# A change to a kernel

A Trainium2 kernel in Tile for eight cores. Each change is traced through the code before it is run; then its result is given, and at the end why.

## The inputs

From the reference program:

~~~python
D_MODEL = 1024
BATCH = 1
SEQ = 512
DEPTH = 2
HEAD_DIM = 64
SB_HEADS = 8
SB_WIDTH = SB_HEADS * HEAD_DIM
CONV_CH = 512
CONV_WIDTH = 3
ATT_HEADS = 16
KV_HEADS = 4
GQA_REP = ATT_HEADS // KV_HEADS
ATT_WIDTH = ATT_HEADS * HEAD_DIM
KV_WIDTH = KV_HEADS * HEAD_DIM
IDX_HEADS = 8
IDX_DIM = 64
TOPK_MAX = 256
REL_BUCKETS = 32
REL_MAX_DIST = 128
FFN_HIDDEN = ((-(-8 * D_MODEL // 3) + 255) // 256) * 256
QBLOCK = 128
EPS = 1e-6
N_EVEN = (DEPTH + 1) // 2
N_ODD = DEPTH // 2
EVEN_IN = 3 * SB_WIDTH + 3 * CONV_CH
ODD_IN = ATT_WIDTH + 2 * KV_WIDTH + IDX_HEADS * IDX_DIM + IDX_DIM + IDX_HEADS
kernel_name = "hybrid_stickbreak_shortconv_dsa_block"
_drawn_inputs = setup_float32
def setup_float32(seed: int = 0) -> dict:
    key = jax.random.key(0)
    ks = jax.random.split(key, 14)
    f32 = jnp.float32
    nrm = lambda k, shape, fan_in: jax.random.normal(k, shape, f32) * fan_in ** -0.5
    return {
        'x': jax.random.normal(ks[0], (BATCH, SEQ, D_MODEL), f32),
        'norm_mix': 1.0 + 0.01 * jax.random.normal(ks[1], (DEPTH, D_MODEL), f32),
        'norm_ffn': 1.0 + 0.01 * jax.random.normal(ks[2], (DEPTH, D_MODEL), f32),
        'ev_w_in': nrm(ks[3], (N_EVEN, D_MODEL, EVEN_IN), D_MODEL),
        'ev_conv_w': nrm(ks[4], (N_EVEN, CONV_WIDTH, CONV_CH), CONV_WIDTH),
        'ev_w_out': nrm(ks[5], (N_EVEN, SB_WIDTH + CONV_CH, D_MODEL), SB_WIDTH + CONV_CH),
        'od_w_in': nrm(ks[6], (N_ODD, D_MODEL, ODD_IN), D_MODEL),
        'od_q_gain': 1.0 + 0.01 * jax.random.normal(ks[7], (N_ODD, HEAD_DIM), f32),
        'od_k_gain': 1.0 + 0.01 * jax.random.normal(ks[8], (N_ODD, HEAD_DIM), f32),
        'od_w_out': nrm(ks[9], (N_ODD, ATT_WIDTH, D_MODEL), ATT_WIDTH),
        'rel_bias': 0.5 * jax.random.normal(ks[10], (REL_BUCKETS, ATT_HEADS), f32),
        'ffn_w_gate': nrm(ks[11], (DEPTH, D_MODEL, FFN_HIDDEN), D_MODEL),
        'ffn_w_up': nrm(ks[12], (DEPTH, D_MODEL, FFN_HIDDEN), D_MODEL),
        'ffn_w_down': nrm(ks[13], (DEPTH, FFN_HIDDEN, D_MODEL), FFN_HIDDEN),
    }
def setup_float32(seed=0):
    import zlib
    import numpy as np
    out = dict(_drawn_inputs(seed))
    spreads = {}
    factors = {'norm_mix': 3.191,
     'norm_ffn': 12.887,
     'od_q_gain': 48.44,
     'od_k_gain': 54.881,
     'rel_bias': 8.0}
    for name, (base, spread) in spreads.items():
        noise = np.random.default_rng([zlib.crc32(name.encode()), seed]).standard_normal(out[name].shape)
        drawn = base * np.exp(spread * noise) if base else spread * noise
        out[name] = __import__('jax').numpy.asarray(drawn.astype(out[name].dtype))
    for name, factor in factors.items():
        out[name] = (out[name] * factor).astype(out[name].dtype)
    return out
def setup_inputs():
    return {k: jnp.asarray(v).astype(jnp.bfloat16) for k, v in setup_float32(0).items()}
~~~

## The kernel

This version passes the check below. Parts that the changes do not touch are left out, as marked.

~~~python
import math
import numpy as np
import ml_dtypes
from contextlib import ExitStack
import concourse.bass as bass
from concourse import mybir
AF = mybir.ActivationFunctionType
ALU = mybir.AluOpType
AX = mybir.AxisListType
BF = mybir.dt.bfloat16
F16 = mybir.dt.float16
F32 = mybir.dt.float32
G = [list(range(8))]
CORE = ("core_a", "core_b", "hbm")
NEG = -1.0e30
EPS = 1e-6
ROUNDS = 7
# ... lines 18 to 31 left out
def _consts():
    i = np.arange(128)
    same = (i[:, None] % 64) == (i[None, :] % 64)
    block = ((i[:, None] // 64) == (i[None, :] // 64))
    ones = np.ones((128, 128))
    anti = ((i[:, None] // 16) == (i[None, :] // 16)) * ((i[:, None] % 16) + (i[None, :] % 16) == 15)
    pairT = np.zeros((128, 128))
    pairT[:64] = same[:64]
    tri = -8.0 * (i[:, None] >= i[None, :])
    cmask = np.where(i[:, None] < i[None, :], 0.0, NEG)
    pairn = same * np.where(i[None, :] < 64, 1.0, -1.0)
    sel = np.zeros((128, 4, 8, 16))
    for c in range(4):
        for f in range(16):
            sel[16 * c + f, c, :, f] = NEG
    cols = [tri, -8.0 * ones, cmask, ones, block, anti, pairT, same, pairn, sel.reshape(128, 512)]
    return np.concatenate(cols, 1).astype(ml_dtypes.bfloat16)
def _constsf():
    i = np.arange(128)
# ... lines 51 to 63 stand in the diff
    x = ins["x"]
    ident_d = nc.inline_tensor(np.eye(128).astype(ml_dtypes.bfloat16), name="ident_c")
    cst_d = nc.inline_tensor(_consts(), name="cst")
    cstf_d = nc.inline_tensor(_constsf(), name="cstf")
    q_i = np.arange(512)
    causal_d = nc.inline_tensor(np.where(q_i[None, :] <= q_i[:, None], 0.0, NEG).astype(ml_dtypes.bfloat16), name="causal")
    onehot = np.zeros((32, 512), np.float32)
    onehot[_bucket_of(511 - q_i), q_i] = 1.0
    onehot_d = nc.inline_tensor(onehot.astype(ml_dtypes.bfloat16), name="onehot")
    es = ExitStack()
    with es:
        W = es.enter_context(tc.sbuf_pool(name="w", bufs=1))
        A = es.enter_context(tc.sbuf_pool(name="a", bufs=1))
        P = es.enter_context(tc.psum_pool(name="p", bufs=1))
        D = es.enter_context(tc.tile_pool(name="d", bufs=1, space=bass.MemoryType.DRAM))
        pid = nc.sync.partition_id()
        def ps(tag, shape=None, dt=F32):
            return P.tile(shape or [128, 512], dt, name="ps_" + tag, tag=tag)
        def sb(name, shape, dt=BF, tag=None):
            return A.tile(shape, dt, name=name, tag=tag or name)
        pin = tc.keep_in_program_order
# ... lines 85 to 94 left out
        xn = [A.tile([128, 1024], BF, name=f"xn{i}", tag=f"og{i}") for i in range(4)]
        ident_t = W.tile([128, 128], BF, name="ident")
        nc.scalar.dma_start(out=ident_t[:], in_=ident_d[:, :])
        ident = ident_t[:]
        gsrc = W.tile([32, 128], BF, name="gsrc")
        nc.scalar.dma_start(out=gsrc[0:16, :], in_=ins["norm_mix"].rearrange("l (k p) -> (l k) p", p=128))
        nc.scalar.dma_start(out=gsrc[16:32, :], in_=ins["norm_ffn"].rearrange("l (k p) -> (l k) p", p=128))
        for t in range(4):
            nc.sync.dma_start(out=xn[t][:], in_=x[0, t * 128:(t + 1) * 128, :])
        w0 = W.tile([128, 8, 6, 64], BF, name="w0")
        win = ins["ev_w_in"]
        for slot, sec in ((0, 0), (1, 3), (2, 1), (3, 4), (5, 2), (4, 5)):
            nc.sync.dma_start(
                out=w0[:, :, slot, :],
                in_=win[0, :, bass.ds(pid * 64 + sec * 512, 64)].rearrange("(k p) c -> p k c", p=128))
        C = W.tile([128, 1664], BF, name="C")
        nc.sync.dma_start(out=C[:, 0:384], in_=cst_d[:, 0:384])
# ... lines 112 to 118 stand in the diff
        nc.sync.dma_start(out=C[:, 384:1664], in_=cst_d[:, 384:1664])
        wo0 = W.tile([128, 8, 1024], BF, name="wo0", tag="wo")
        for hf in range(2):
            for q4 in range(4):
                nc.sync.dma_start(out=wo0[hf * 64:(hf + 1) * 64, 2 * q4:2 * q4 + 2, :],
                                  in_=ins["ev_w_out"][0, hf * 512 + q4 * 128:hf * 512 + (q4 + 1) * 128, :].rearrange("(c p) n -> p c n", p=64))
        wg = W.tile([128, 8, 384], BF, name="wg")
        wu = W.tile([128, 8, 384], BF, name="wu")
        wd = W.tile([128, 3, 1024], BF, name="wd")
# ... lines 128 to 130 left out
        def load_up(l):
            for k in range(4):
                for t_, nm in ((wg, "ffn_w_gate"), (wu, "ffn_w_up")):
                    nc.sync.dma_start(out=t_[:, 2 * k:2 * k + 2, 0:352], in_=ins[nm][l, k * 256:(k + 1) * 256, :].rearrange("(k p) c -> p k c", p=128))
        def load_down(l):
            for k in range(2):
# ... lines 137 to 147 stand in the diff
        gate_d = D.tile([8, 64], BF, name="gate_d")
        def after(n, ap):
            g = nc.sync.dma_start(out=gate_d[n:n + 1, 0:16], in_=ap)
            return tc.issue_after(g.ins)
        epsb = W.tile([128, 1], F32, name="epsb")
        nc.vector.memset(epsb[:], EPS)
        warm = W.tile([128, 512], BF, name="warm")
        nc.vector.memset(warm[:], 0.0)
        def warmup(n, lhsT=None, rhs=None, tag="t1"):
# ... lines 157 to 163 stand in the diff
        xs = [A.tile([128, 1024], BF, name=f"xs{t}", tag=f"hall{t}") for t in range(4)]
        ptb = [ps("z%d" % k, [128, 2, 512], BF) for k in range(4)]
# ... lines 166 to 172 stand in the diff
            nc.scalar.activation(lnv[:, t:t + 1], ss[:, t:t + 1], AF.Ln, bias=epsb[:], scale=1.0 / 1024)
            nc.scalar.activation(rs[:, t:t + 1], lnv[:, t:t + 1], AF.Exp, scale=-0.5)
            nc.vector.tensor_scalar_mul(xs[t][:], xn[t][:], rs[:, t:t + 1])
            for kt in range(8):
                nc.tensor.transpose(ptb[kt // 2][:, kt % 2, t * 128:(t + 1) * 128], xs[t][:, kt * 128:(kt + 1) * 128], ident)
        tc.keep_in_program_order(nc.scalar.preload_act_table(AF.Softplus))
# ... lines 179 to 185 stand in the diff
                nc.scalar.activation(xT[:, kt, :], ptb[kt // 2][:, kt % 2, :], AF.Copy, scale=gT[:, kt:kt + 1])
            else:
                nc.vector.tensor_scalar_mul(xT[:, kt, :], ptb[kt // 2][:, kt % 2, :], gT[:, kt:kt + 1])
        pA, pB, pC = ps("b0"), ps("b1"), ps("t0")
        for pp, sl, pr in ((pA, slice(0, 2), slice(0, 128)), (pB, slice(2, 4), slice(0, 128))):
            for kt in range(8):
                nc.tensor.matmul(pp[pr, :], w0[:, kt, sl, :], xT[:, kt, :], start=kt == 0, stop=kt == 7)
# ... lines 193 to 213 stand in the diff
            for b2 in range(b, 4):
                off = (b2 - b) * 128
                nc.tensor.matmul(z[:, off:], tri if b2 == b else m8, spt[b2][:], start=False, stop=b2 == 3, skip_group_check=True)
        pV = ps("t1", [128, 4, 64])
        for t in range(4):
            for kt in range(8):
                nc.tensor.matmul(pV[:, t, :], xT[:, kt, t * 128:(t + 1) * 128], w0[:, kt, 5, :], start=kt == 0, stop=kt == 7)
        nc.vector.tensor_copy(vS0[:], pV[:])
        pO = ps("b0", [64, 512])
# ... lines 223 to 227 left out
        cat = A.tile([128, 512], BF, name="cat")
# ... lines 229 to 231 left out
        h_ = slice(64, 128)
        nc.vector.tensor_copy(cwf[h_], cw[h_])
        nc.vector.tensor_tensor(out=gg[h_], in0=BT[h_], in1=pC[h_, :], op=ALU.mult)
        nc.vector.tensor_scalar_mul(yy[h_], gg[h_], cwf[h_, 2:3])
        nc.vector.scalar_tensor_tensor(out=yy[h_, 1:512], in0=gg[h_, 0:511], scalar=cwf[h_, 1:2], in1=yy[h_, 1:512], op0=ALU.mult, op1=ALU.add)
        nc.vector.scalar_tensor_tensor(out=yy[h_, 2:512], in0=gg[h_, 0:510], scalar=cwf[h_, 0:1], in1=yy[h_, 2:512], op0=ALU.mult, op1=ALU.add)
        own = lambda ap: ap.rearrange("p (c s f) -> p c s f", c=4, s=8)
        cat4 = cat[:].rearrange("p (s c f) -> p c s f", s=8, c=4)
# ... lines 240 to 245 stand in the diff
        xoT = A.tile([128, 8, 64], BF, name="xoT")
        nc.vector.tensor_copy(xoT[:], pxo[:])
        catR = A.tile([128, 8, 64], BF, name="catR")
        coll(catR[:], cat[:].rearrange("p (s f) -> p s f", s=8), rearrange="R p S f -> S p R f")
        with after(0, catR[0:1, 0, 0:16]):
            load_down(0)
# ... lines 252 to 263 stand in the diff
                self.pn = ps("t1", [128, 64])
                self.xg = sb("xg", [128, 8, 64], F32)
                self.sq = sb("sq", [128, 8, 64], BF)
            def feed(self, xt, kts=(0, 8), rows=(0, 64)):
# ... lines 268 to 274 stand in the diff
                l_ = sb("nl", [128, 64], F32)
                self.r = sb("nr", [128, 64], F32)
                nc.scalar.activation(l_[:], self.pn[:], AF.Ln, bias=epsb[:], scale=1.0 / 1024)
                nc.scalar.activation(self.r[:], l_[:], AF.Exp, scale=-0.5)
            def apply(self, h, kts=(0, 8), rows=(0, 64)):
                (a, b), (c, d) = kts, rows
                nc.vector.tensor_tensor(out=h, in0=self.xg[:, a:b, c:d],
                                        in1=self.r[:, c:d].unsqueeze(1).to_broadcast([128, b - a, d - c]), op=ALU.mult)
        def out_proj(w_, a_, tags, xres, xout, nm):
            for hf in range(2):
                po = ps(tags[hf], [128, 4, 64])
                cs = (4 * hf, 4 * hf + 4)
                for ct in range(*cs):
                    for c in range(8):
                        nc.tensor.matmul(po[:, ct - cs[0], :], w_[:, c, ct * 128:(ct + 1) * 128], a_[:, c, :], start=c == 0, stop=c == 7)
                nc.vector.tensor_tensor(out=xout[:, cs[0]:cs[1], :], in0=po[:], in1=xres[:, cs[0]:cs[1], :], op=ALU.add)
                nm.feed(xout, kts=cs)
        x1 = A.tile([128, 8, 64], F32, name="x1")
        nm = Norm(16, "h0")
        out_proj(wo0, catR, ("b0", "b1"), xoT, x1, nm)
        RC = ((0, 16), (16, 32), (32, 48), (48, 64))
# ... lines 296 to 301 stand in the diff
                h = A.tile([128, 8, b - a], BF, name=f"hs{l}_{i}", tag=f"hs{i}")
                nm.apply(h[:], rows=(a, b))
                hs.append(h)
                halls.append(A.tile([128, 8, 8 * (b - a)], BF, name=f"hall{l}_{i}", tag=f"hall{i}"))
            with tc.collective(replica_groups=G, shared_outs=[t[:] for t in halls] + outs_, sems=NR + sems) as cc:
# ... lines 307 to 313 stand in the diff
                    a, b = RC[i]
                    n = b - a
                    pg = ps(("b0", "z0")[i % 2], [128, 3, 8 * n])
                    pu = ps(("b1", "z1")[i % 2], [128, 3, 8 * n])
                    for m in range(3):
                        for pp, w_ in ((pg, wg), (pu, wu)):
                            for kt in range(8):
                                pin(nc.tensor.matmul(pp[:, m, :], w_[:, kt, m * 128:(m + 1) * 128], halls[i][:, :, kt * n:(kt + 1) * n], start=kt == 0, stop=kt == 7))
                    sg = sb("sg%d" % (i % 2), [128, 3, 8 * n], F32)
                    nc.scalar.activation(sg[:], pg[:], AF.Silu)
                    hd = A.tile([128, 3, 8 * n], BF, name=f"hid{l}_{i}", tag=f"hid{i % 2}")
                    nc.vector.tensor_tensor(out=hd[:], in0=pu[:], in1=sg[:], op=ALU.mult)
                    hds[i] = hd
                front(0)
                for i in range(NR):
                    if i + 1 < NR:
                        front(i + 1)
                    back(cc, i, RC[i][0], RC[i][1], hds[i])
                    if i > 0:
                        fin(cc, i - 1)
                fin(cc, NR - 1)
# ... lines 335 to 364 stand in the diff
            for hf in range(2):
                pd = ps(("z2", "z3")[hf], [128, 4, 8 * n])
                for c in range(4):
                    ct = 4 * hf + c
                    for m in range(3):
                        pin(nc.tensor.matmul(pd[:, c, :], wd[:, m, ct * 128:(ct + 1) * 128], hd[:, m, :], start=m == 0, stop=m == 2))
                pdv = pd[:].rearrange("p c (s f) -> p s c f", s=8)
                if hf == 0:
                    nc.scalar.activation(part[:, :, 0:4, :], pdv, AF.Copy)
                else:
                    nc.vector.tensor_copy(part[:, :, 4:8, :], pdv)
# ... lines 376 to 398 stand in the diff
        pk = ps("z0", [128, 64])
        for kt in range(8):
            nc.tensor.matmul(pk[:], wid[:, kt, :, :], h1[:, kt, :], start=kt == 0, stop=kt == 7)
        kiT = A.tile([128, 64], BF, name="kiT")
        nc.scalar.activation(kiT[:], pk[:], AF.Copy)
        kiA = A.tile([128, 8, 64], BF, name="kiA")
        qi = A.tile([128, 4, 128], BF, name="qi")
        qb = A.tile([128, 8, 128], BF, name="qb")
        nc.gpsimd.memset(qi[:], 0.0)
        nc.gpsimd.memset(qb[:], 0.0)
        gq = W.tile([128, 2], F32, name="gq")
        nc.vector.tensor_scalar_mul(gq[:, 0:1], qkg[:, 0:1], 0.125)
        nc.vector.tensor_tensor(out=gq[:, 1:2], in0=gq[:, 0:1], in1=qkg[:, 1:2], op=ALU.mult)
        kA = A.tile([128, 8, 128], BF, name="kA", tag="xT")
        vD = D.tile([8, 64, 256], BF, name="vD")
        vS = A.tile([128, 4, 256], BF, name="vS")
        kn = A.tile([128, 128], BF, name="kn")
        vO = A.tile([64, 256], BF, name="vO")
# ... lines 417 to 432 stand in the diff
            nc.vector.tensor_scalar_mul(wsel[0:64, :], pwv[0:64, :, 0], sc_)
            nc.vector.tensor_scalar_mul(wsel[64:128, :], pwv[64:128, :, 1], sc_)
            dwt = A.tile([128, 4, 128], BF, name="dwt")
# ... lines 436 to 449 stand in the diff
                else:
# ... lines 451 to 469 stand in the diff
                pss = ps(ptag, [128, n])
                nc.tensor.matmul(pss[:], block, sq_[:, 0:n], start=True, stop=True)
                l_ = sb("hl", [128, 512], F32)
                r_ = sb("hr", [128, 512], F32)
                nc.scalar.activation(l_[:, 0:n], pss[:], AF.Ln, bias=epsb[:], scale=1.0 / 64)
                nc.scalar.activation(r_[:, 0:n], l_[:, 0:n], AF.Exp, scale=-0.5)
                return r_
            with tc.issue_after(last.ins):
                pkk = ps("t0", [128, 128])
                for g in range(2):
                    for kt in range(8):
# ... lines 481 to 483 left out
                pv = ps("z1", [64, 256])
# ... lines 485 to 491 left out
            with tc.issue_after(last.ins):
                pq = ps("b0", [128, 512])
                for j in range(8):
                    for h2 in range(2):
                        c0 = HEADS[j][h2] * 64
                        for kt in range(8):
                            nc.tensor.matmul(pq[h2 * 64:h2 * 64 + 64, j * 64:(j + 1) * 64], w1[:, kt, c0:c0 + 64], h1[:, kt, :], start=kt == 0, stop=kt == 7)
                r_ = head_rstd(pq, 512, "z2", None)
                qs = sb("qs", [128, 512], F32)
                nc.scalar.activation(qs[:], pq[:], AF.Copy)
                for h2 in range(2):
                    s = slice(h2 * 64, h2 * 64 + 64)
                    for gp in range(2):
                        v4 = lambda ap: ap[s, gp * 256:(gp + 1) * 256].rearrange("p (r c f) -> p c r f", r=4, c=4)
                        nc.gpsimd.tensor_tensor(out=qb[s, gp * 4:gp * 4 + 4, s].rearrange("p c (r f) -> p c r f", r=4), in0=v4(qs), in1=v4(r_), op=ALU.mult)
# ... lines 507 to 513 stand in the diff
                    nc.sync.dma_start(out=bias[16 * h:16 * h + 16, 4 * gp:4 * gp + 4, :], in_=ew[:, :, bass.ds(112 - pid * 16, 512)])
            wo1 = W.tile([128, 8, 1024], BF, name="wo1", tag="wo")
            for h2 in range(2):
                for q4 in range(2):
                    r0 = HEADS[4 * q4][h2] * 64
                    for q2 in range(2):
                        nc.sync.dma_start(out=wo1[h2 * 64:(h2 + 1) * 64, 4 * q4 + 2 * q2:4 * q4 + 2 * q2 + 2, :],
                                          in_=ins["od_w_out"][0, r0 + q2 * 128:r0 + (q2 + 1) * 128, :].rearrange("(c p) n -> p c n", p=64))
            load_up(1)
# ... lines 523 to 531 stand in the diff
        cnta = A.tile([128, ROUNDS], F32, name="cnta")
# ... lines 533 to 541 stand in the diff
                nc.scalar.activation(ja[:], psc2[:], AF.Sign, scale=-1.0, bias=thr[:, r, 1:2], accum_out=cnta[:, r:r + 1])
                nc.vector.tensor_scalar(out=jd[:], in0=psc[:], scalar1=thr[:, r, 0:1], scalar2=None, op0=ALU.is_ge, op1=ALU.add, accum_out=cntd[:, r:r + 1])
                pin(nc.vector.tensor_scalar(out=cnd[:, r, 0:1], in0=cntd[:, r:r + 1], scalar1=128.0, scalar2=None, op0=ALU.is_ge))
# ... lines 545 to 560 stand in the diff
            cu = sb("cu", [128, 512], F16)
            vv = sb("vv", [128, 512], BF, tag="catR")
            hi_ = A.tile([128, 1], F32, name="hi_")
            nlt = A.tile([128, 1], F32, name="nlt")
            need = A.tile([128, 1], F32, name="need")
            pin(nc.vector.tensor_tensor(out=hi_[:], in0=lo_, in1=stp(ROUNDS - 1), op=ALU.add))
            pin(nc.vector.tensor_scalar(out=ul[:], in0=psc[:], scalar1=lo_, scalar2=None, op0=ALU.is_lt, op1=ALU.add, accum_out=nlt[:]))
            nc.scalar.activation(us[:], psc2[:], AF.Sign, scale=-1.0, bias=hi_[:])
            nc.vector.scalar_tensor_tensor(out=ee[:], in0=us[:], scalar=0.0, in1=ul[:], op0=ALU.is_gt, op1=ALU.subtract)
            nc.vector.tensor_tensor_scan(out=cu[:], data0=ee[:], data1=warm[:], initial=0.0, op0=ALU.add, op1=ALU.add)
            nc.vector.tensor_scalar(out=need[:], in0=cu[:, 511:512], scalar1=nlt[:], scalar2=-384.0, op0=ALU.add, op1=ALU.add)
            nc.vector.scalar_tensor_tensor(out=vv[:], in0=cu[:], scalar=need[:], in1=ee[:], op0=ALU.is_gt, op1=ALU.mult)
        at = A.tile([128, 8, 64], BF, name="at")
# ... lines 574 to 580 stand in the diff
            for k, gp in enumerate(gps_):
                nc.tensor.matmul(pl[:, k, :], qb[:, 4 * gp + c, :], kA[:, :, gp * 64:(gp + 1) * 64].rearrange("p r (c f) -> p c r f", c=4)[:, 0:c + 1],
                                 start=True, stop=False, skip_group_check=True)
                pin(nc.tensor.matmul(pl[:, k, :], anti, bias[:, 4 * gp + 3 - c, 0:w], start=False, stop=c == 0, skip_group_check=True))
                for m in masks:
                    pin(nc.tensor.matmul(pl[:, k, :], sel[:, c, :], m[0:64, 0:w], start=False, stop=m is masks[-1], skip_group_check=True))
            return pl
# ... lines 588 to 651 stand in the diff
        recf = [A.tile([128, 8, 128], BF, name=f"recf{i}", tag=f"rec{i}") for i in range(NR)]
        outg = [A.tile([128, 8, 128], BF, name=f"outg{i}", tag=f"og{i}") for i in range(NR)]
        def more1(cc, halls):
            nc.vector.tensor_copy(x3b[:], x3[:])
            inc = cc.remote_dma_broadcast_einops(x3r[:], x3b[:], remote_sem=cc.sems[3 * NR], rearrange="R p S f -> S p R f")
            pin_pool()
            cc.wait_inc(cc.sems[3 * NR], inc, acquire=[x3r[:]])
            for i, (a, b) in enumerate(RC):
                nc.vector.tensor_copy(x3c[:, i, 0:8 * (b - a)].rearrange("p (r f) -> p r f", r=8), x3r[:, :, a:b])
        def back1(cc, i, a, b, hd):
# ... lines 662 to 664 left out
                pd = ps(("z2", "z3")[hf])
# ... lines 666 to 672 left out
            inc = cc.remote_dma_broadcast_einops(recf[i][0:n], part[0:n], remote_sem=cc.sems[NR + i], rearrange="R p S f -> S p R f")
            cc.wait_inc(cc.sems[NR + i], inc, acquire=[recf[i][0:n]])
            pin_pool()
        def fin1(cc, i):
            a, b = RC[i]
            n = 8 * (b - a)
            pf = ps(("t0", "t1")[i % 2], [128, 128])
# ... lines 680 to 684 left out
            inc = cc.remote_dma_broadcast_einops(outg[i][0:n], fo[0:n, :], remote_sem=cc.sems[2 * NR + i], repeat="R p f -> S p R f")
            cc.wait_inc(cc.sems[2 * NR + i], inc, acquire=[outg[i][0:n]])
# ... lines 687 to 689 left out
~~~

## The check

Each version is built for the chip and then run in the instruction-level simulator with its race detector on. The run must end, and the outputs must be finite and agree with the reference within bounds. A version can fail by a data race, a semaphore race, a deadlock, NaN or inf, wrong values, a read of memory that it has not written, or a refusal by the build. The simulator fills memory that was never written with NaN and refuses most reads of bytes that still belong to an earlier tile. Tile gives a tile its slot at its first write; tiles of one tag take their slots in the order in which the code first writes them, while other ready work may be reordered; a deadlock over slots is found when the kernel is built.

## Change 1, to the kernel above

~~~diff
--- before.py
+++ after.py
@@ -51,13 +51,14 @@
     same = ((i[:, None] % 64) == (i[None, :] % 64)).astype(float)
     lo = -same * (i[:, None] >= 64)
     half = (i // 64)[:, None]
-    off = np.zeros((128, ROUNDS, 2))
+    off = np.zeros((128, ROUNDS + 1, 2))
     st = np.zeros((128, ROUNDS))
     for r in range(ROUNDS):
-        off[:, r, 0] = (1 + 2 * half[:, 0]) * 5.0 ** -(r + 1)
-        off[:, r, 1] = (2 + 2 * half[:, 0]) * 5.0 ** -(r + 1)
-        st[:, r] = 5.0 ** -(r + 1)
-    return np.concatenate([same, lo, off.reshape(128, -1), st], 1).astype(np.float32)
+        st[:, r] = 1.01 * 5.0 ** -(r + 1)
+        off[:, r, 0] = (1 + 2 * half[:, 0]) * st[:, r]
+        off[:, r, 1] = (2 + 2 * half[:, 0]) * st[:, r]
+    dif = off[:, 1:] - off[:, :-1, 0:1]
+    return np.concatenate([same, lo, off[:, 0] - 0.005, dif.reshape(128, -1), st], 1).astype(np.float32)
 def kernel(tc, ins, outs):
     nc = tc.nc
     out = outs[0]
@@ -112,7 +113,6 @@
         tri, m8, cmask, ones, block, anti, pairT, same, pairn = (C[:, 128 * k:128 * (k + 1)] for k in range(9))
         sel = C[0:64, 1152:1664].rearrange("p (c m) -> p c m", c=4)
         cw = W.tile([128, 3], BF, name="cw")
-        nc.sync.dma_start(out=cw[64:128, :], in_=ins["ev_conv_w"][0].rearrange("t c -> c t"))
         xo = A.tile([64, 1024], BF, name="xo")
         for c in range(4):
             nc.sync.dma_start(out=xo[16 * c:16 * c + 16, :], in_=x[0, bass.ds(pid * 16 + 128 * c, 16), :])
@@ -137,11 +137,17 @@
                 nc.sync.dma_start(out=wd[:, k, :], in_=ins["ffn_w_down"][l, k * 128:(k + 1) * 128, :])
             nc.sync.dma_start(out=wd[0:96, 2, :], in_=ins["ffn_w_down"][l, 256:352, :])
         load_up(0)
-        cstf = W.tile([128, 256 + 3 * ROUNDS], F32, name="cstf")
+        cstf = W.tile([128, 258 + 3 * ROUNDS], F32, name="cstf")
         cm = W.tile([64, 512], BF, name="cm")
         qkg = W.tile([128, 2], BF, name="qkg")
         rb = W.tile([32, 16], BF, name="rb")
         oh = W.tile([32, 512], BF, name="oh")
+        nc.gpsimd.dma_start(out=cw[64:128, :], in_=ins["ev_conv_w"][0].rearrange("t c -> c t"))
+        nc.gpsimd.dma_start(out=rb[:], in_=ins["rel_bias"][:, :])
+        nc.gpsimd.dma_start(out=oh[:], in_=onehot_d[:, :])
+        for hf in range(2):
+            nc.gpsimd.dma_start(out=qkg[hf * 64:(hf + 1) * 64, 0:1], in_=ins["od_q_gain"].rearrange("o d -> d o"))
+            nc.gpsimd.dma_start(out=qkg[hf * 64:(hf + 1) * 64, 1:2], in_=ins["od_k_gain"].rearrange("o d -> d o"))
         w1v = ins["od_w_in"][0].rearrange("(k p) c -> p k c", p=128)
         w1 = W.tile([128, 8, 2120], BF, name="w1")
         wid = W.tile([128, 8, 2, 64], BF, name="wid")
@@ -157,7 +163,7 @@
             pw_ = ps(tag)
             for _ in range(n):
                 nc.tensor.matmul(pw_[:], lhsT if lhsT is not None else warm[:, 0:128], rhs if rhs is not None else warm[:], start=True, stop=True)
-        warmup(14)
+        warmup(10)
         ss = A.tile([128, 4], F32, name="ss")
         lnv = A.tile([128, 4], F32, name="lnv")
         rs = A.tile([128, 4], F32, name="rs")
@@ -166,7 +172,7 @@
         for t in range(4):
             junk = sb("junk%d" % (t % 2), [128, 1024], BF, tag=("hl", "hr")[t % 2])
             if t % 2 == 0:
-                nc.scalar.activation(junk[:], xn[t][:], AF.Square, accum_out=ss[:, t:t + 1])
+                pin(nc.scalar.activation(junk[:], xn[t][:], AF.Square, accum_out=ss[:, t:t + 1]))
             else:
                 nc.vector.scalar_tensor_tensor(out=junk[:], in0=xn[t][:], scalar=1.0, in1=xn[t][:],
                                                op0=ALU.mult, op1=ALU.mult, accum_out=ss[:, t:t + 1])
@@ -179,7 +185,7 @@
         gps = ps("t0", [128, 32], BF)
         nc.tensor.transpose(gps[:], gsrc[:], ident[0:32, 0:32])
         gT = W.tile([128, 32], F32, name="gT")
-        nc.vector.tensor_copy(gT[:], gps[:])
+        pin(nc.vector.tensor_copy(gT[:], gps[:]))
         xT = A.tile([128, 8, 512], BF, name="xT", tag="xT")
         for kt in range(8):
             if kt % 2 == 0:
@@ -193,21 +199,22 @@
         AT = A.tile([128, 512], BF, name="AT")
         BT = A.tile([128, 512], BF, name="BT")
         nc.scalar.activation(AT[:], pA[:], AF.Copy)
-        nc.vector.tensor_copy(BT[:, 0:256], pB[:, 0:256])
-        nc.scalar.activation(BT[:, 256:512], pB[:, 256:512], AF.Copy)
+        nc.vector.tensor_copy(BT[:], pB[:])
         vS0 = A.tile([128, 4, 64], BF, name="vS0")
         zt, spt = [], []
+        for kt in range(4):
+            pin(nc.tensor.matmul(pC[64:128, :], w0[:, kt, 4, :], xT[:, kt, :], start=kt == 0, stop=False))
         for b in range(4):
             n = 512 - 128 * b
             z = ps("z%d" % b, [128, n])
-            nc.tensor.matmul(z[:], BT[0:64, b * 128:(b + 1) * 128], AT[0:64, b * 128:512], start=True, stop=False, skip_group_check=True)
-            nc.tensor.matmul(z[:, 0:128], ident, cmask, start=False, stop=True, skip_group_check=True)
+            pin(nc.tensor.matmul(z[:], BT[0:64, b * 128:(b + 1) * 128], AT[0:64, b * 128:512], start=True, stop=False, skip_group_check=True))
+            pin(nc.tensor.matmul(z[:, 0:128], ident, cmask, start=False, stop=True, skip_group_check=True))
             s_ = sb("sp%d" % b, [128, n], F16)
             nc.scalar.activation(s_[:], z[:], AF.Softplus, scale=0.125)
             zt.append(z)
             spt.append(s_)
-        for kt in range(8):
-            nc.tensor.matmul(pC[64:128, :], w0[:, kt, 4, :], xT[:, kt, :], start=kt == 0, stop=kt == 7)
+        for kt in range(4, 8):
+            pin(nc.tensor.matmul(pC[64:128, :], w0[:, kt, 4, :], xT[:, kt, :], start=False, stop=kt == 7))
         tc.keep_in_program_order(nc.scalar.preload_act_table_set(LNEXP))
         for b in (3, 2, 1, 0):
             z = zt[b]
@@ -240,6 +247,12 @@
         nc.vector.tensor_tensor(out=cat4[h_], in0=own(AT[h_]), in1=own(yy[h_]), op=ALU.mult)
         nc.scalar.activation(cat4[0:64, 0:2], own(pO[:])[:, 0:2], AF.Copy)
         nc.vector.tensor_copy(cat4[0:64, 2:4], own(pO[:])[:, 2:4])
+        ebf = W.tile([16, 1024], BF, name="ebf")
+        eps_ = ps("t1", [16, 512])
+        nc.tensor.matmul(eps_[:], rb[:], oh[:], start=True, stop=True)
+        nc.vector.tensor_copy(ebf[:, 0:512], eps_[:])
+        nc.gpsimd.memset(ebf[:, 512:1024], NEG)
+        ed = D.tile([16, 1024], BF, name="ed")
         pxo = ps("t0", [128, 8, 64], BF)
         for kt in range(8):
             nc.tensor.transpose(pxo[:, kt, :], xo[:, kt * 128:(kt + 1) * 128], ident[0:64, 0:64])
@@ -252,12 +265,7 @@
             nc.sync.dma_start(out=cstf[:], in_=cstf_d[:, :])
             for c in range(4):
                 nc.sync.dma_start(out=cm[16 * c:16 * c + 16, :], in_=causal_d[bass.ds(pid * 16 + 128 * c, 16), :])
-            for hf in range(2):
-                nc.sync.dma_start(out=qkg[hf * 64:(hf + 1) * 64, 0:1], in_=ins["od_q_gain"].rearrange("o d -> d o"))
-                nc.sync.dma_start(out=qkg[hf * 64:(hf + 1) * 64, 1:2], in_=ins["od_k_gain"].rearrange("o d -> d o"))
-            nc.sync.dma_start(out=rb[:], in_=ins["rel_bias"][:, :])
-            nc.sync.dma_start(out=oh[:], in_=onehot_d[:, :])
-        warmup(8, lhsT=cat[:, 0:128], tag="t0")
+        warmup(5, lhsT=cat[:, 0:128], tag="t0")
         class Norm:
             def __init__(self, gcol, name):
                 self.gcol, self.name = gcol, name
@@ -268,7 +276,7 @@
                 (a, b), (c, d) = kts, rows
                 nc.scalar.activation(self.sq[:, a:b, c:d], xt[:, a:b, c:d], AF.Square)
                 for kt in range(a, b):
-                    nc.tensor.matmul(self.pn[:, c:d], ones, self.sq[:, kt, c:d], start=kt == 0, stop=kt == 7, skip_group_check=True)
+                    self.last = nc.tensor.matmul(self.pn[:, c:d], ones, self.sq[:, kt, c:d], start=kt == 0, stop=kt == 7, skip_group_check=True)
                 nc.vector.tensor_tensor(out=self.xg[:, a:b, c:d], in0=xt[:, a:b, c:d],
                                         in1=gT[:, self.gcol + a:self.gcol + b].unsqueeze(2).to_broadcast([128, b - a, d - c]), op=ALU.mult)
             def rstd(self):
@@ -296,6 +304,8 @@
         NR = len(RC)
         def ffn(l, nm, more, back, fin, sems, outs_):
             nm.rstd()
+            with tc.issue_after(nm.last.ins):
+                warmup(8, tag="t0")
             tc.keep_in_program_order(nc.scalar.preload_act_table(AF.Silu))
             hs, halls = [], []
             for i, (a, b) in enumerate(RC):
@@ -307,7 +317,7 @@
                 for i in range(NR):
                     inc = cc.remote_dma_broadcast_einops(halls[i][:], hs[i][:].rearrange("p k f -> p (k f)"), remote_sem=cc.sems[i], repeat="R p f -> S p R f")
                     cc.wait_inc(cc.sems[i], inc, acquire=[halls[i][:]])
-                warmup(6, lhsT=hs[0][:].rearrange("p k f -> p (k f)"), tag="t0")
+                warmup(3, lhsT=hs[0][:].rearrange("p k f -> p (k f)"), tag="t0")
                 more(cc, halls)
                 hds = {}
                 def front(i):
@@ -335,30 +345,14 @@
         x2 = A.tile([128, 8, 64], F32, name="x2")
         recs = [A.tile([128, 8, 8 * (b - a)], BF, name=f"rec0_{i}", tag=f"rec{i}") for i, (a, b) in enumerate(RC)]
         nm1 = []
-        eds = []
         def more0(cc, halls):
             with after(1, halls[NR - 1][0:1, 0, 0:16]):
                 for k in range(4):
                     nc.sync.dma_start(out=w1[:, 2 * k:2 * k + 2, 1536:2120], in_=w1v[:, 2 * k:2 * k + 2, 1536:2120])
-            ebf = W.tile([16, 1024], BF, name="ebf")
-            eps_ = ps("z2", [16, 512])
-            nc.tensor.matmul(eps_[:], rb[:], oh[:], start=True, stop=True)
-            nc.vector.tensor_copy(ebf[:, 0:512], eps_[:])
-            nc.vector.memset(ebf[:, 512:1024], NEG)
-            ed = D.tile([16, 1024], BF, name="ed")
-            nc.sync.dma_start(out=ed[:], in_=ebf[:])
-            eds.append(ed)
+                for d2 in range(2):
+                    nc.sync.dma_start(out=wid[:, :, d2, :], in_=w1v[:, :, 2048:2112])
+                nc.sync.dma_start(out=ed[:], in_=ebf[:])
         bias = W.tile([128, 8, 512], BF, name="bias")
-        def rest_w1(i):
-            with after(2 + i, recs[i][0:1, 0, 0:16]):
-                if i == 0:
-                    for d2 in range(2):
-                        nc.sync.dma_start(out=wid[:, :, d2, :], in_=w1v[:, :, 2048:2112])
-                    for k in range(2):
-                        nc.sync.dma_start(out=w1[:, 4 * k:4 * k + 4, 1024:1536], in_=w1v[:, 4 * k:4 * k + 4, 1024:1536])
-                else:
-                    for k in range(4 * i - 4, 4 * i):
-                        nc.sync.dma_start(out=w1[:, k, 0:1024], in_=w1v[:, k, 0:1024])
         def back0(cc, i, a, b, hd):
             n = b - a
             part = A.tile([128, 8, 8, n], BF, name=f"part0_{i}", tag=f"part{i}")
@@ -376,23 +370,34 @@
             inc = cc.remote_dma_broadcast_einops(recs[i][:], part[:].rearrange("p s c f -> p s (c f)"), remote_sem=cc.sems[NR + i], rearrange="R p S f -> S p R f")
             cc.wait_inc(cc.sems[NR + i], inc, acquire=[recs[i][:]])
             pin_pool()
-            if i < 3:
-                rest_w1(i)
+            if i == 0:
+                with after(2, recs[0][0:1, 0, 0:16]):
+                    for k in range(4):
+                        nc.sync.dma_start(out=w1[:, 2 * k:2 * k + 2, 1024:1536], in_=w1v[:, 2 * k:2 * k + 2, 1024:1536])
             if i == NR - 1:
                 tc.keep_in_program_order(nc.scalar.preload_act_table_set(LNEXP))
+        wps = None
         def fin0(cc, i):
+            nonlocal wps
             a, b = RC[i]
             n = b - a
             if not nm1:
                 nm1.append(Norm(8, "h1"))
             psum = ps("t0", [128, 8, n])
+            if i == NR - 2:
+                wps = ps("b0")
             for s in range(8):
                 pin(nc.tensor.matmul(psum[:], ident, recs[i][:, s, :], start=s == 0, stop=s == 7))
+            if i >= NR - 2:
+                for _ in range((4, 3)[i - NR + 2]):
+                    pin(nc.tensor.matmul(wps[:], warm[:, 0:128], warm[:], start=True, stop=True))
             nc.vector.tensor_tensor(out=x2[:, :, a:b], in0=psum[:], in1=x1[:, :, a:b], op=ALU.add)
             nm1[0].feed(x2, rows=(a, b))
         ffn(0, nm, more0, back0, fin0, NR, [t[:] for t in recs])
         nm = nm1[0]
         nm.rstd()
+        with tc.issue_after(nm.last.ins):
+            warmup(4, tag="b0")
         h1 = A.tile([128, 8, 64], BF, name="h1")
         for hf in range(2):
             nm.apply(h1[:, 4 * hf:4 * hf + 4, :], kts=(4 * hf, 4 * hf + 4))
@@ -417,16 +422,17 @@
         with tc.collective(replica_groups=G, shared_outs=[kiA[:], kA[:], vD[:]], sems=3) as cc:
             inc = cc.remote_dma_broadcast_einops(kiA[:], kiT[:], remote_sem=cc.sems[0], repeat="R p f -> S p R f")
             cc.wait_inc(cc.sems[0], inc, acquire=[kiA[:]])
-            pqi = ps("b0", [128, 4, 64])
-            for hp in range(4):
-                for kt in range(8):
-                    nc.tensor.matmul(pqi[:, hp, :], w1[:, kt, 1536 + hp * 128:1536 + (hp + 1) * 128], h1[:, kt, :], start=kt == 0, stop=kt == 7)
+            with after(3, kiA[0:1, 0, 0:16]):
+                for k in range(8):
+                    nc.sync.dma_start(out=w1[:, k, 0:1024], in_=w1v[:, k, 0:1024])
             pw = ps("z1", [128, 8])
             for h2 in range(2):
                 for kt in range(8):
                     nc.tensor.matmul(pw[h2 * 64:h2 * 64 + 64, :], h1[:, kt, :], w1[:, kt, 2112:2120], start=kt == 0, stop=kt == 7)
-            nc.scalar.activation(qi[0:64, :, 0:64], pqi[0:64], AF.Copy)
-            nc.vector.tensor_copy(qi[64:128, :, 64:128], pqi[64:128])
+            pqi = [ps("b0", [128, 2, 64]), ps("z2", [128, 2, 64])]
+            for hp in range(4):
+                for kt in range(8):
+                    nc.tensor.matmul(pqi[hp // 2][:, hp % 2, :], w1[:, kt, 1536 + hp * 128:1536 + (hp + 1) * 128], h1[:, kt, :], start=kt == 0, stop=kt == 7)
             wsel = A.tile([128, 4], F32, name="wsel")
             sc_ = 1.0 / math.sqrt(64 * 8)
             pwv = pw[:].rearrange("p (a b) -> p a b", b=2)
@@ -436,14 +442,18 @@
             dwn = A.tile([128, 4, 128], BF, name="dwn")
             for hp in range(4):
                 nc.vector.tensor_scalar_mul(dwn[:, hp, :], pairn, wsel[:, hp:hp + 1])
-            for hp in range(4):
-                nc.vector.tensor_scalar_mul(dwt[:, hp, :], same, wsel[:, hp:hp + 1])
-            psc = ps("b1", [128, 512])
+                nc.scalar.activation(dwt[:, hp, :], same, AF.Copy, scale=wsel[:, hp:hp + 1])
+            for s in (slice(0, 64), slice(64, 128)):
+                nc.scalar.activation(qi[s, 0:2, s], pqi[0][s], AF.Copy)
+                nc.vector.tensor_copy(qi[s, 2:4, s], pqi[1][s])
             psn = ps("t1", [128, 512])
+            psc, psc2 = ps("b1", [128, 512]), ps("z3", [128, 512])
+            for p_ in (psc, psc2):
+                nc.tensor.matmul(p_[:], pairT[0:64, :], cm[:], start=True, stop=False, skip_group_check=True)
             rls = []
             for hp in range(4):
-                pdt = ps("z%d" % hp)
-                dot = nc.tensor.matmul(pdt[:], qi[:, hp, :], kiA[:].rearrange("p r (c f) -> p c r f", c=4), start=True, stop=True)
+                pdt = ps(("z0", "z1", "z2", "t0")[hp])
+                pin(nc.tensor.matmul(pdt[:], qi[:, hp, :], kiA[:].rearrange("p r (c f) -> p c r f", c=4), start=True, stop=True))
                 rl = sb("rl%d" % hp, [128, 512], BF)
                 if hp % 2 == 0:
                     nc.scalar.activation(rl[:], pdt[:], AF.Relu)
@@ -451,19 +461,18 @@
                     nc.vector.tensor_scalar_max(rl[:], pdt[:], 0.0)
                 rls.append(rl)
             for hp in range(4):
-                nc.tensor.matmul(psn[:], dwn[:, hp, :], rls[hp][:], start=hp == 0, stop=hp == 3)
-            nc.tensor.matmul(psc[:], pairT[0:64, :], cm[:], start=True, stop=False)
-            for hp in range(4):
-                last = nc.tensor.matmul(psc[:], dwt[:, hp, :], rls[hp][:], start=False, stop=hp == 3)
+                pin(nc.tensor.matmul(psn[:], dwn[:, hp, :], rls[hp][:], start=hp == 0, stop=hp == 3))
             rmx = A.tile([128, 1], F32, name="rmx")
             nc.vector.reduce_max(out=rmx[:], in_=psn[:], axis=AX.X)
             prg = ps("t1", [128, 2])
-            nc.tensor.matmul(prg[:, 0:1], cstf[:, 0:128], rmx[:], start=True, stop=True)
-            pin(nc.tensor.matmul(prg[:, 1:2], cstf[:, 128:256], rmx[:], start=True, stop=True))
-            psc2 = ps("z3", [128, 512])
-            pin(nc.tensor.matmul(psc2[:], pairT[0:64, :], cm[:], start=True, stop=False))
             for hp in range(4):
-                last = nc.tensor.matmul(psc2[:], dwt[:, hp, :], rls[hp][:], start=False, stop=hp == 3)
+                if hp == 3:
+                    pin(nc.tensor.matmul(prg[:, 0:1], cstf[:, 0:128], rmx[:], start=True, stop=True))
+                    pin(nc.tensor.matmul(prg[:, 1:2], cstf[:, 128:256], rmx[:], start=True, stop=True))
+                pin(nc.tensor.matmul(psc[:], dwt[:, hp, :], rls[hp][:], start=False, stop=hp == 3, skip_group_check=True))
+            for hp in range(4):
+                last = nc.tensor.matmul(psc2[:], dwt[:, hp, :], rls[hp][:], start=False, stop=hp == 3, skip_group_check=True)
+                pin(last)
             def head_rstd(pp_, n, ptag, sq_eng):
                 sq_ = sb("hsq", [128, 512], BF)
                 nc.scalar.activation(sq_[:, 0:n], pp_[:], AF.Square)
@@ -507,7 +516,6 @@
         for r in range(8):
             vload = nc.sync.dma_start(out=vS[16 * r:16 * r + 16, :, :], in_=vD[r].rearrange("(c f) n -> f c n", c=4))
         with tc.issue_after(vload.ins):
-            ed = eds[0]
             for gp in range(2):
                 for h in range(8):
                     ew = bass.AP(ed[:].tensor, (gp * 8 + h) * 1024, [[1, 16], [128, 4], [1, 624]])
@@ -523,9 +531,9 @@
             load_down(1)
         rg = A.tile([128, 2], F32, name="rg")
         nc.vector.tensor_copy(rg[:], prg[:])
-        offs = A.tile([128, ROUNDS * 3], F32, name="offs")
-        nc.vector.tensor_scalar_mul(offs[:], cstf[:, 256:256 + 3 * ROUNDS], rg[:, 0:1])
-        base = A.tile([128, ROUNDS + 1], F32, name="base")
+        offs = A.tile([128, 2 + ROUNDS * 3], F32, name="offs")
+        nc.vector.tensor_scalar_mul(offs[:], cstf[:, 256:258 + 3 * ROUNDS], rg[:, 0:1])
+        base = A.tile([128, 1], F32, name="base")
         thr = A.tile([128, ROUNDS, 2], F32, name="thr")
         pre = A.tile([128, ROUNDS, 2], F32, name="pre")
         cntd = A.tile([128, ROUNDS], F32, name="cntd")
@@ -533,9 +541,8 @@
         cnd = A.tile([128, ROUNDS, 2], BF, name="cnd")
         jd = sb("jd", [128, 512], BF, tag="AT")
         ja = sb("ja", [128, 512], BF, tag="BT")
-        nc.vector.tensor_copy(base[:, 0:1], rg[:, 1:2])
-        nc.vector.tensor_scalar_add(thr[:, 0, :], offs[:, 0:2], base[:, 0:1])
-        stp = lambda r: offs[:, 2 * ROUNDS + r:2 * ROUNDS + r + 1]
+        nc.vector.tensor_scalar_add(thr[:, 0, :], offs[:, 0:2], rg[:, 1:2])
+        stp = lambda r: offs[:, 2 + 2 * ROUNDS + r:3 + 2 * ROUNDS + r]
         pnn = ps("t1", [128, ROUNDS])
         with tc.high_priority():
             for r in range(ROUNDS):
@@ -545,16 +552,14 @@
                 pin(nc.vector.tensor_scalar(out=cnd[:, r, 1:2], in0=cnta[:, r:r + 1], scalar1=256.0, scalar2=None, op0=ALU.is_le))
                 nc.tensor.matmul(pnn[:, r:r + 1], same, cnd[:, r, 0:1], start=True, stop=False, skip_group_check=True)
                 last = nc.tensor.matmul(pnn[:, r:r + 1], same, cnd[:, r, 1:2], start=False, stop=True, skip_group_check=True)
-                if r > 0:
-                    pin(nc.vector.scalar_tensor_tensor(out=base[:, r:r + 1], in0=pnn[:, r - 1:r], scalar=stp(r - 1), in1=base[:, r - 1:r], op0=ALU.mult, op1=ALU.add))
+                pin(nc.vector.tensor_scalar_add(pre[:, r, :], offs[:, 2 + 2 * r:4 + 2 * r], thr[:, r, 0:1]))
                 if r + 1 < ROUNDS:
-                    pin(nc.vector.tensor_scalar_add(pre[:, r, :], offs[:, 2 * r + 2:2 * r + 4], base[:, r:r + 1]))
                     pin(nc.vector.scalar_tensor_tensor(out=thr[:, r + 1, :], in0=pnn[:, r:r + 1].to_broadcast([128, 2]), scalar=stp(r), in1=pre[:, r, :], op0=ALU.mult, op1=ALU.add))
                 if r >= ROUNDS - 3:
                     with tc.issue_after(last.ins):
                         warmup(3, tag="z1")
-            nc.vector.scalar_tensor_tensor(out=base[:, ROUNDS:ROUNDS + 1], in0=pnn[:, ROUNDS - 1:ROUNDS], scalar=stp(ROUNDS - 1), in1=base[:, ROUNDS - 1:ROUNDS], op0=ALU.mult, op1=ALU.add)
-            lo_ = base[:, ROUNDS:ROUNDS + 1]
+            nc.vector.scalar_tensor_tensor(out=base[:], in0=pnn[:, ROUNDS - 1:ROUNDS], scalar=stp(ROUNDS - 1), in1=pre[:, ROUNDS - 1, 0:1], op0=ALU.mult, op1=ALU.add)
+            lo_ = base[:]
             ul = sb("ul", [128, 512], BF, tag="cat")
             us = sb("us", [128, 512], BF, tag="AT")
             ee = sb("ee", [128, 512], BF, tag="gg")
@@ -574,7 +579,7 @@
         nmx = A.tile([128, 8], F32, name="nmx")
         sm = A.tile([128, 8], F32, name="sm")
         rv = A.tile([128, 8], F32, name="rv")
-        prn, banks = {}, {}
+        prn = {}
         def logits(c, gps_, tag, masks=()):
             w = 128 * (c + 1)
             pl = ps(tag, [128, len(gps_), w])
@@ -588,64 +593,76 @@
         def mask(c, gps_, pl, m, last):
             for k, gp in enumerate(gps_):
                 nc.tensor.matmul(pl[:, k, :], sel[:, c, :], m[0:64, 0:128 * (c + 1)], start=False, stop=last, skip_group_check=True)
-        def soft(c, gps_, pl):
-            w, n, o = 128 * (c + 1), len(gps_), 2 * c + gps_[0]
-            nc.vector.reduce_max(out=nmx[:, o:o + n], in_=pl[:], axis=AX.X, negate=True)
-            for k, gp in enumerate(gps_):
-                q = o + k
-                pr = sb("pr%d" % (q % 2), [128, 512], BF)
-                nc.scalar.activation(pr[:, 0:w], pl[:, k, :], AF.Exp, bias=nmx[:, q:q + 1], accum_out=sm[:, q:q + 1])
-                nc.vector.reciprocal(rv[:, q:q + 1], sm[:, q:q + 1])
-                pn_ = A.tile([128, w], BF, name=f"pn{q}")
-                nc.vector.tensor_scalar_mul(pn_[:], pr[:, 0:w], rv[:, q:q + 1])
-                prn[q] = pn_
-        def apply_v(c, gp, tag, eng):
+        def r_max(c, gp, pl):
+            q = 2 * c + gp
+            return nc.vector.reduce_max(out=nmx[:, q:q + 1], in_=pl, axis=AX.X, negate=True)
+        def expo(c, gp, pl):
+            q, w = 2 * c + gp, 128 * (c + 1)
+            pr = sb("pr%d" % (q % 4), [128, 512], BF)
+            prs[q] = pr
+            return nc.scalar.activation(pr[:, 0:w], pl, AF.Exp, bias=nmx[:, q:q + 1], accum_out=sm[:, q:q + 1])
+        def norm_p(c, gp):
+            q, w = 2 * c + gp, 128 * (c + 1)
+            pin(nc.vector.reciprocal(rv[:, q:q + 1], sm[:, q:q + 1]))
+            pn_ = A.tile([128, w], BF, name=f"pn{q}")
+            prn[q] = pn_
+            pin(nc.vector.tensor_scalar_mul(pn_[:], prs[q][:, 0:w], rv[:, q:q + 1]))
+        def turn(c, gp):
             q, n = 2 * c + gp, c + 1
-            pT = ps(tag, [128, n, 128], BF)
+            pT = ps(("t1", "b1")[q % 2], [128, n, 128], BF)
             for kt in range(n):
-                nc.tensor.transpose(pT[:, kt, :], prn[q][:, kt * 128:(kt + 1) * 128], ident)
+                pin(nc.tensor.transpose(pT[:, kt, :], prn[q][:, kt * 128:(kt + 1) * 128], ident))
+            pts[q] = pT
+        def apply_v(c, gp):
+            q, n = 2 * c + gp, c + 1
             prT = A.tile([128, n, 128], BF, name=f"prT{q}", tag="prT%d" % (q % 3))
-            if eng:
-                nc.vector.tensor_copy(prT[:], pT[:])
+            if q % 2:
+                pin(nc.vector.tensor_copy(prT[:], pts[q][:]))
             else:
-                nc.scalar.activation(prT[:], pT[:], AF.Copy)
+                pin(nc.scalar.activation(prT[:], pts[q][:], AF.Copy))
             for h2 in range(2):
                 s = slice(h2 * 64, h2 * 64 + 64)
                 g = 2 * gp + h2
                 for kt in range(n):
-                    nc.tensor.matmul(pat[s, 4 * gp:4 * gp + 4, 16 * c:16 * c + 16], vS[:, kt, g * 64:(g + 1) * 64], prT[:, kt, s], start=kt == 0, stop=kt == n - 1, skip_group_check=True)
+                    pin(nc.tensor.matmul(pat[gp][s, :, 16 * c:16 * c + 16], vS[:, kt, g * 64:(g + 1) * 64], prT[:, kt, s], start=kt == 0, stop=kt == n - 1, skip_group_check=True))
+        prs, pts = {}, {}
         l0 = logits(0, (0, 1), "t0")
+        lg = {(0, gp): l0[:, gp, :] for gp in range(2)}
         l3 = [logits(3, (0,), "z0"), logits(3, (1,), "z1")]
         l2 = [logits(2, (0,), "z2"), None]
-        soft(0, (0, 1), l0)
+        for gp in range(2):
+            r_max(0, gp, lg[0, gp])
+            expo(0, gp, lg[0, gp])
         l2[1] = logits(2, (1,), "t0")
         pre_m = [(3, (0,), l3[0]), (3, (1,), l3[1]), (2, (0,), l2[0]), (2, (1,), l2[1])]
         for c, g_, pl in pre_m:
             mask(c, g_, pl, ul, False)
+            lg[c, g_[0]] = pl[:, 0, :]
         with tc.issue_after(last.ins):
             warmup(5, tag="b0")
-        pat = ps("b0", [128, 8, 64])
+        pat = [ps("b0", [128, 4, 64]), None]
         for c, g_, pl in pre_m:
             mask(c, g_, pl, vv, True)
         l1 = logits(1, (0, 1), "z3", (ul, vv))
-        soft(3, (0,), l3[0])
-        soft(3, (1,), l3[1])
-        apply_v(3, 0, "t1", 0)
-        soft(2, (0,), l2[0])
-        apply_v(3, 1, "b1", 1)
-        soft(2, (1,), l2[1])
-        apply_v(2, 0, "t1", 0)
-        soft(1, (0, 1), l1)
-        apply_v(2, 1, "b1", 0)
-        apply_v(0, 0, "t1", 1)
-        apply_v(0, 1, "b1", 1)
-        apply_v(1, 0, "t1", 0)
-        apply_v(1, 1, "b1", 1)
-        nc.scalar.activation(at[:, 0:4, :], pat[:, 0:4, :], AF.Copy)
-        nc.vector.tensor_copy(at[:, 4:8, :], pat[:, 4:8, :])
+        for gp in range(2):
+            lg[1, gp] = l1[:, gp, :]
+        order = [(3, 0), (3, 1), (2, 0), (2, 1), (1, 0), (1, 1), (0, 0), (0, 1)]
+        for k in range(len(order) + 2):
+            if k < 6:
+                pin(r_max(*order[k], lg[order[k]]))
+                pin(expo(*order[k], lg[order[k]]))
+            if k == 1:
+                pat[1] = ps("z0", [128, 4, 64])
+            if 1 <= k <= 8:
+                norm_p(*order[k - 1])
+                turn(*order[k - 1])
+            if k >= 2:
+                apply_v(*order[k - 2])
+        nc.scalar.activation(at[:, 0:4, :], pat[0][:], AF.Copy)
+        nc.vector.tensor_copy(at[:, 4:8, :], pat[1][:])
         x3 = A.tile([128, 8, 64], F32, name="x3")
         nm = Norm(24, "h2")
-        out_proj(wo1, at, ("z0", "z1"), x2, x3, nm)
+        out_proj(wo1, at, ("z1", "z2"), x2, x3, nm)
         x3b = A.tile([128, 8, 64], BF, name="x3b")
         x3r = A.tile([128, 8, 64], BF, name="x3r")
         x3c = A.tile([128, NR, 128], BF, name="x3c")
~~~

### Trace

1. The diff in order.
   - Constants: `off` gets an eighth row, and `dif` and a -0.005 shift are added.
   - The `cw`, `rb`, `oh` and `qkg` loads move to the gpsimd queue, and `cstf` widens to 258+21.
   - Warmup counts change, and there are pins on Square and `gT`.
   - `BT` is copied by one engine, and the `pC` group (t0) is split around the z matmuls.
   - `ebf`/`eps_` move ahead of `pxo`, from z2 to t1, and `ed` is allocated there.
   - `Norm.last` is added, with warmups issued after it.
   - The `w1`/`wid` loads are rearranged under gates 1, 2 and 3, and `wps` is added in b0.
   - `pqi` is split over b0 and z2, `dwt` moves to ScalarE, `psc2` starts earlier, the `pdt` tags become z0, z1, z2, t0, and the `prg` matmuls move.
   - The search recurrence goes through `pre` and `thr`.
   - The softmax becomes `r_max`, `expo`, `norm_p`, `turn` and `apply_v`, with tags pr0..pr3 and almost everything pinned. `pat` is split over b0 and z0, and `out_proj` uses z1 and z2.

2. Constants. The width is 128+128+2+14+7 = 279, and `258 + 3 * ROUNDS` = 279. `offs` has 2+21 = 23 columns, filled from 256:279. Column `2 + 2 * ROUNDS + r` runs 16..22, the `st` part. These agree.

3. Is the recurrence right? With B_r the base of round r, thr[r,0] = B_r + off[r,0]. `pre[r] = dif[r] + thr[r,0]` = B_r + off[r+1]. Adding count·st(r) gives thr[r+1].
   - For r=0, `thr[:, 0, :]` is min + (off0 - 0.005)·range.
   - For r=3, `offs[:, 8:10]` is dif[3], as wanted.
   - For r=6, off[7] is zero, so `pre[:, 6, 0:1]` is B_6 and `base` is B_6 + count·st(6).
   - The grid spans -0.005 to 1.005 of the range. Rows with few causal entries keep a base below their minimum. The values hold.

4. Are `rb` and `oh` written before `eps_`? `nc.gpsimd.dma_start(out=rb[:]...)` and the one for `oh` precede the matmul under the same names. `cw` is also loaded before `cwf` reads it. `ebf`'s second half is memset by GpSimd in SBUF, which is legal. `ed` is written in `more0` before `bias` reads it. In t1 the `pV` tile is read by `vS0` before `eps_`, and `eps_` is read before `Norm.pn` is written.

5. Does the split `pC` group lose its sum? `start=kt == 0` occurs once. The z starts go to banks z0..z3, and the Trainium skill (PSUM page) says a first matmul clears bits only in its own bank and quadrants. The sum survives.

6. `wps`: front(2) uses b0 and its tile is read before fin(2), where `wps` is first written. fin(3) writes the same tile. `wps = None` stands in the function scope, so `nonlocal` binds.

7. Index scores.
   - `pqi[0]` in b0 is read by ScalarE, `pqi[1]` in z2 by VectorE.
   - `pdt` 2 takes z2 after the copies into `qi`, and `pdt` 1 takes z1 after `wsel`. No reader of the old tiles needs the new ones.
   - `psn` in t1 is read by `reduce_max` before `prg` is written. The pinned `prg` matmuls wait for `rmx`, which depends only on earlier pinned matmuls.
   - `psc` and `psc2` start once and then accumulate in their own banks.
   - The ScalarE Copy with a [P,1] scale is the form the engine takes.

8. Softmax slots. `pr = sb("pr%d" % (q % 4), [128, 512], BF)` with q = 2c+gp. Pool A has `bufs=1`, so each tag has one slot. Expo calls in written order:
   - the first loop: q=0 → pr0, q=1 → pr1
   - k=0: (3,0), q=6 → pr2
   - k=1: (3,1), q=7 → pr3
   - k=2: (2,0), q=4 → pr0
   - k=3: (2,1), q=5 → pr1
   - k=4: q=2 → pr2; k=5: q=3 → pr3

   Readers: `norm_p(*order[k - 1])` reads `prs[q]`. q=6 is read at k=1, q=7 at k=2, q=4 at k=3, q=5 at k=4, q=2 at k=5, q=3 at k=6, q=0 at k=7 and q=1 at k=8.

9. Is pr0 free when q=4 wants it? Its first tile (q=0) still has a reader, `tensor_scalar_mul(pn_[:], prs[q][:, 0:w], ...)` for q=0 at k=7. The slot is released only after every access of the tile, so the activation of q=4 must wait for that multiply. Could the scheduler bring it forward? Its inputs, `sm` column 0 and pr0, are ready early. Both the reciprocal and the multiply are wrapped in `pin`, which is `tc.keep_in_program_order`, and both are on VectorE. The pinned multiply for q=4 at k=3 stands before them in that engine's kept order.

10. The chain closes:
    - expo q=4 (ScalarE) needs slot pr0.
    - Slot pr0 needs the VectorE multiply of q=0 (k=7).
    - That multiply stands behind the pinned VectorE multiply of q=4 (k=3).
    - The multiply of q=4 reads `prs[4]`, which expo q=4 produces.

    pr1 repeats it with q=5 and q=1. For pr2 and pr3 the old reader (k=1, k=2) comes before the new write (k=4, k=5), so those are sound. Only the two tiles filled ahead of the loop are caught. The cycle does not depend on timing.

11. Remaining places. `pat[1]` takes z0 at k=1, after expo of (3,0) at k=0 has read l3[0]. `turn` alternates t1 and b1: at k=3, q=4 needs t1, whose q=6 tile is read by `apply_v` at k=2. `prT` tags go 0, 1, 1, 2, 2, 0, 0, 1, each old tile being read by matmuls of an earlier trip. `out_proj` takes z1 and z2 after their logits. None of these adds a fault.

12. Weighing. The threshold arithmetic, the moved loads and the bank changes close. The cycle over pr0 is present on every schedule and would be met while slots are assigned, before any simulated value exists. The forecast is a deadlock over the pr0 slot, found at build, with pr1 in the same state.

Verdict before the run: it deadlocks (chance of passing: 4 in 100).

### Result

The version deadlocked.

~~~text
concourse.bass_interp.DeadlockException: Deadlock detected!
Tile pr0_1548 (needed by I-1549, InstActivation from kernel.py::603) is waiting for a slot of tag 'pr0' (without tag= or offset=, a tile's tag is its name) of pool 'a' (bufs=1); all of that tag's slots are held by pr0_1500.
If the tiles on a line above must be live at the same time, raise bufs= for their tag or give some of them another tag.
Core 0, ins I-1559, InstActivation from kernel.py::622 deadlocked waiting for instruction I-1549, InstActivation from kernel.py::603 to start in instruction I-1559
Core 0, ins I-1560, InstMatmult from kernel.py::627 deadlocked waiting for instruction I-1559, InstActivation from kernel.py::622 to complete in instruction I-1560
Core 0, ins I-1561, InstMatmult from kernel.py::627 deadlocked waiting for instruction I-1559, InstActivation from kernel.py::622 to complete in instruction I-1561
Core 0, ins I-1561, InstMatmult from kernel.py::627 deadlocked waiting for instruction I-1560, InstMatmult from kernel.py::627 to start in instruction I-1561
Core 0, ins I-1562, InstMatmult from kernel.py::627 deadlocked waiting for instruction I-1561, InstMatmult from kernel.py::627 to start in instruction I-1562
Core 0, ins I-1564, InstMatmult from kernel.py::627 deadlocked waiting for instruction I-156
~~~

## Trying a fix

Steps 9 and 10 found this: pr0_1548 is the q=4 tile, I-1549 its expo, and pr0_1500 the q=0 tile. I-1559 is the q=6 copy queued behind. Normalising q=0 and q=1 before the loop frees pr0 and pr1 without another tag.

~~~diff
--- before.py
+++ after.py
@@ -634,4 +634,5 @@
             r_max(0, gp, lg[0, gp])
             expo(0, gp, lg[0, gp])
+            norm_p(0, gp)
         l2[1] = logits(2, (1,), "t0")
         pre_m = [(3, (0,), l3[0]), (3, (1,), l3[1]), (2, (0,), l2[0]), (2, (1,), l2[1])]
@@ -655,5 +656,6 @@
                 pat[1] = ps("z0", [128, 4, 64])
             if 1 <= k <= 8:
-                norm_p(*order[k - 1])
+                if k < 7:
+                    norm_p(*order[k - 1])
                 turn(*order[k - 1])
             if k >= 2:
~~~

The pinned multiplies of q=0 and q=1 now stand before the loop, so expo of q=4 and q=5 finds free slots. Each pn tile has its own tag, so both results survive until trips 7 and 8, and no memory is added. The early pair needs only its own logits and exponentials, so it adds no cycle. The remaining risk is a fault elsewhere in this large change that the deadlock hid. Chance of passing: 85 in 100.

The patched version passed the check.

The run confirms that freeing pr0 and pr1 ahead of the loop cures the deadlock without a tag more; the patched version was not run on a chip. The patch gives up the late place of the multiplies of q=0 and q=1: `r_max(3, 0)` now stands behind that of q=1.

## Why change 1 failed

The rule that decides the case: a slot of a `bufs=1` tag is released only after the last reader of its tile, and a kept program order forbids moving that reader ahead of pinned work on its engine. The release rule shows in the message, the kept order in `pin`. Before the change, `soft` wrote each `pr` tile and its multiply together, before the next tile of that tag, so two tags were enough.

The trace in hindsight. Steps 8 to 10 decided it, and they hold. The recounts agree: 128+128+2+14+7 = 279 constant columns, 2+21 = 23 columns of `offs`, and the `prT` tags 0, 1, 1, 2, 2, 0, 0, 1. The message settles pr0; the same cycle on pr1, with q=5 and q=1, is not printed by it. The threshold recurrence, the moved loads and the bank reuse were not run in the failing version. The patched version keeps those lines unchanged, and its pass shows them acceptable to the check.

To carry over. When tiles of a `bufs=1` pool rotate through tags by an index, and some are filled ahead of a loop whose consumers are pinned, list for each tag the last reader of the old tile and the first write of the next. The old reader must not stand, in its engine's kept order, behind work that needs the new tile.
